# A change to a kernel

A Trainium2 kernel in Tile. Each change is traced through the code before it is run; then its result is given, and at the end why.

## The inputs

From the reference program:

~~~python
D_MODEL = 1024
BATCH = 1
SEQ = 512
DEPTH = 1
GRID_W = 64
CTX_LEN = 256
GLA_HEADS = 4
GLA_DK = 64
GLA_DV = 128
GLA_KEY = GLA_HEADS * GLA_DK
GLA_VAL = GLA_HEADS * GLA_DV
GLA_RANK = 16
GLA_CHUNK = 64
GATE_NORMALIZER = 16.0
POOL_WINDOWS = (2, 4, 8, 16)
POOL_GROUPS = 4
POOL_CH = 128
POOL_WIDTH = POOL_GROUPS * POOL_CH
N_BRANCHES = 2
N_EXPERTS = 16
D_EXPERT = 1024
EC_CAPACITY = 2
EPS = 1e-6
CTX_COLS = (GLA_KEY, GLA_VAL, GLA_RANK, GLA_RANK)
N_CTX_COLS = GLA_KEY + GLA_VAL + 2 * GLA_RANK
ALL_COLS = (N_CTX_COLS, GLA_KEY, GLA_VAL, POOL_WIDTH, N_BRANCHES * D_MODEL)
D_IN = N_CTX_COLS + GLA_KEY + GLA_VAL + POOL_WIDTH + N_BRANCHES * D_MODEL
DEPTH_2 = 2
HEAD_DIM = 64
ROPE_THETA = 10000.0
NORM_EPS = 1e-6
QUERY_BLOCK = 128
N_MEM = 256
SWA_HEADS = 8
SWA_KV_HEADS = 2
SWA_WINDOW = 128
NSA_HEADS = 8
NSA_KV_GROUPS = 2
NSA_CMP_BLOCK = 32
NSA_CMP_STRIDE = 16
NSA_SEL_BLOCK = 64
NSA_N_SEL = 16
NSA_WINDOW = 512
NSA_FORCE_BONUS = 1e4
MLA_HEADS = 8
N_BRANCH = 3
def setup_inputs(seed=0):
    out = dict(first_inputs(seed))
    for name, value in second_inputs(seed + 1).items():
        if name != "x":
            out[name + "_2"] = value
    return out
def setup_inputs(seed=0):
    import zlib
    import numpy as np
    out = dict(_drawn_inputs(seed))
    spreads = {}
    factors = {'ctx': 2.72,
     'c_ctx': 3.761,
     'norm1_g': 6.382,
     'norm2_g': 7.023,
     'b_decay': 6.935,
     'gla_norm_g': 8.0,
     'swa_sinks_2': 5.187,
     'nsa_pe_k_2': 8.0,
     'nsa_pe_v_2': 2.712,
     'mla_q_norm_2': 4.65,
     'mla_kv_norm_2': 2.802,
     'norm_xattn_2': 3.425}
    for name, (base, spread) in spreads.items():
        noise = np.random.default_rng([zlib.crc32(name.encode()), seed]).standard_normal(out[name].shape)
        drawn = base * np.exp(spread * noise) if base else spread * noise
        out[name] = jnp.asarray(drawn.astype(out[name].dtype))
    for name, factor in factors.items():
        out[name] = (out[name] * factor).astype(out[name].dtype)
    return out
~~~

## The kernel

This version passes the check below. Parts that the changes do not touch are left out, as marked.

~~~python
import concourse.bass as bass
import concourse.tile as tile
from concourse import mybir
F32 = mybir.dt.float32
F32R = mybir.dt.float32r
I32 = mybir.dt.int32
U8 = mybir.dt.uint8
AF = mybir.ActivationFunctionType
ALU = mybir.AluOpType
AX = mybir.AxisListType.X
P = 128
T = 512
NT = 4
CT = 256
D = 1024
ND = 8
EPS = 1e-6
NEG = -1e30
class Kern:
    def __init__(self, tc, a, out, probe=None):
        self.tc, self.nc, self.a, self.out = tc, tc.nc, a, out
        self.probe = probe or (lambda *args: None)
    def bank(self, tag, bufs):
        return self.psum.tile([P, 512], F32, tag=tag, name=tag, bufs=bufs)
    def hi_lo(self, src, hi, lo, scale=None):
        nc = self.nc
        if scale is None:
            nc.scalar.copy(hi, src)
            nc.vector.tensor_tensor(lo, src, hi.bitcast(F32), op=ALU.subtract)
        else:
            nc.scalar.activation(hi, src, AF.Copy, scale=scale)
            nc.vector.scalar_tensor_tensor(lo, src, scale, hi.bitcast(F32), op0=ALU.mult, op1=ALU.subtract)
    def wraw(self, src, r0, nk, c0, C):
        raw = self.wp.tile([P, self.WR], F32, tag="wr", name="wr", bufs=self.WRB)
        raw = raw[:, :nk * C].rearrange("p (k c) -> p k c", c=C)
        self.nc.sync.dma_start(raw, src[r0:r0 + nk * P, c0:c0 + C].rearrange("(k p) c -> p k c", p=P))
        return raw
    def wtiles(self, nk, C):
        hi = self.wp.tile([P, self.WR], F32R, tag="wh", name="wh", bufs=self.WHB)
        lo = self.wp.tile([P, self.WR], F32R, tag="wl", name="wl", bufs=self.WHB)
        return tuple(t[:, :nk * C].rearrange("p (k c) -> p k c", c=C) for t in (hi, lo))
    def wload(self, src, r0, nk, c0, C):
        raw = self.wraw(src, r0, nk, c0, C)
        hi, lo = self.wtiles(nk, C)
        self.hi_lo(raw, hi, lo)
        return hi, lo
    def mm3(self, ps, w, x, ks, start=True, stop=True):
        nc = self.nc
        n = len(ks)
        for i, (kw, kx) in enumerate(ks):
            nc.tensor.matmul(ps, w[0](kw), x[0](kx), start=start and i == 0, stop=False)
            nc.tensor.matmul(ps, w[0](kw), x[1](kx), start=False, stop=False)
            nc.tensor.matmul(ps, w[1](kw), x[0](kx), start=False, stop=stop and i == n - 1)
    def proj_T(self, ps, w, c, M, x, n0, N, nk, start=True, stop=True, k0=0):
        self.mm3(
            ps,
            tuple((lambda k, t=t: t[:, k, c:c + M]) for t in w),
            tuple((lambda k, t=t: t[:, k, n0:n0 + N]) for t in x),
            [(k, k0 + k) for k in range(nk)], start, stop,
        )
    def proj_tok(self, ps, w, c, C, x, n0, nk, start=True, stop=True, k0=0):
        nc = self.nc
        for k in range(nk):
            xh, xl = (t[:, k0 + k, n0:n0 + P] for t in x)
            wh, wl = (t[:, k, c:c + C] for t in w)
            nc.tensor.matmul(ps, xh, wh, start=start and k == 0, stop=False)
            nc.tensor.matmul(ps, xh, wl, start=False, stop=False)
            nc.tensor.matmul(ps, xl, wh, start=False, stop=stop and k == nk - 1)
    def sq_acc(self, acc, src, first, N):
        nc = self.nc
        if first:
            nc.scalar.activation(acc, src, AF.Square)
            return
        sq = self.sp.tile([P, 512], F32, tag="tm", name="sq", bufs=5)
        nc.scalar.activation(sq[:, :N], src, AF.Square)
        nc.vector.tensor_tensor(acc, acc, sq[:, :N], op=ALU.add)
    def rstd(self, acc, n, N, dst):
        nc = self.nc
        nt = N // P
        ps = self.bank(self.pst, 2)
        for t in range(nt):
            nc.tensor.matmul(ps[:, t:t + 1], acc[:, t * P:(t + 1) * P], self.ones[:, 0:1], start=True, stop=True)
        v, y, w = (self.sp.tile([P, 4], F32, tag="rs", name="rs", bufs=6)[:, :nt] for _ in range(3))
        nc.vector.tensor_scalar(v, ps[:, :nt], 1.0 / n, EPS, op0=ALU.mult, op1=ALU.add)
# ... lines 85 to 90 left out
        ps = self.bank(self.pst, 2)
        for t in range(nt):
            nc.tensor.matmul(ps[:, t * P:(t + 1) * P], y[:, t:t + 1].to_broadcast([P, P]), self.ident, start=True, stop=True)
        nc.scalar.copy(dst, ps[:, :N])
    def load_T(self, src, ntok, dst):
        nc = self.nc
        nt = ntok // P
        for t in range(nt):
            tm = self.cp.tile([P, D], F32, tag="tm", name="tm", bufs=4)
# ... lines 100 to 103 left out
        for k in range(ND):
            ps = self.bank("t", 2)
            for t in range(nt):
                nc.tensor.transpose(ps[:, t * P:(t + 1) * P], tms[t][:, k * P:(k + 1) * P], self.ident)
            (nc.scalar.copy if k % 2 else nc.vector.tensor_copy)(dst[:, k], ps[:, :ntok])
    def columns(self, name, parts):
        nc = self.nc
        n = sum(v.shape[0] // P for v in parts)
        rows = self.tmp("rows")[:, :P]
        cols = self.cst.tile([P, n], F32, name=name)
        r, offs = 0, []
# ... lines 115 to 119 left out
        ps = self.bank(self.pst, 2)
        nc.tensor.transpose(ps[:, :n], rows[:n, :], self.ident[:n, :n])
        nc.vector.tensor_copy(cols, ps[:, :n])
        return cols, offs
    def run(self):
        tc, nc, a = self.tc, self.nc, self.a
        with tc.tile_pool(name="cst", bufs=1) as self.cst:
            cst = self.cst
            self.pst = "t"
            self.xT = cst.tile([P, ND, T], F32, name="xT")
            self.ident = self.const("k_ident")
            self.ones = cst.tile([P, P], F32, name="ones")
            nc.vector.memset(self.ones, 1.0)
            self.block1()
            self.block2()
    def const(self, name, dt=F32, pool=None):
        src = self.a[name]
        t = (pool or self.cst).tile(list(src.shape), dt, name=name)
        self.nc.gpsimd.dma_start(t, src)
        return t
    def block1(self):
        tc, nc, a = self.tc, self.nc, self.a
        self.WR, self.WRB, self.WHB = 1024, 3, 2
        with tc.tile_pool(name="wp1", bufs=1) as self.wp, tc.tile_pool(name="b1", bufs=1) as self.sp, tc.tile_pool(name="dr1", bufs=1, space=bass.MemoryType.DRAM) as self.dram:
            with tc.tile_pool(name="psA", bufs=1, space=bass.MemoryType.PSUM) as self.psum:
                names = ["norm1_g", "norm2_g", "ada_b", "final_norm_g", "pool_scale", "gla_norm_g", "c", "c_ctx"]
                flat = [a[n] if len(a[n].shape) == 1 else a[n][0] for n in names]
                cols, off = self.columns("cols1", flat)
                self.c1 = {n: cols[:, o:o + v.shape[0] // P] for n, o, v in zip(names, off, flat)}
                self.mixer1()
        self.WR, self.WRB, self.WHB = 1024, 6, 4
        with tc.tile_pool(name="wpm", bufs=1) as self.wp, tc.tile_pool(name="moe", bufs=1) as self.sp:
            self.moe()
    def ada_first(self):
        nc, a, sp = self.nc, self.a, self.sp
        cc = sp.tile([P, 2, ND], F32, name="cc")
        th = sp.tile([P, 2, ND], F32, name="cth")
        for i, n in enumerate(("c", "c_ctx")):
            nc.scalar.activation(th[:, i], self.c1[n], AF.Tanh, scale=0.5)
            nc.vector.scalar_tensor_tensor(cc[:, i], th[:, i], 1.0, self.c1[n], op0=ALU.add, op1=ALU.mult)
        nc.vector.tensor_scalar(cc, cc, 0.5, None, op0=ALU.mult)
        self.cc = cc
        row = self.cp.tile([2, 2048], F32, name="adarow")
        w = a["ada_w"][0]
        for n in range(4):
            ps = self.bank("mm", 3)
            for q in range(4):
                if q % 2:
                    raw = self.wraw(w, q * 256, 2, n * 512, 512)
                else:
                    raw = self.cp.tile([P, 2, 512], F32, tag="aw", name="aw", bufs=3)
                    nc.sync.dma_start(raw, w[q * 256:q * 256 + 256, n * 512:n * 512 + 512].rearrange("(k p) c -> p k c", p=P))
                for i in range(2):
                    k = 2 * q + i
                    nc.tensor.matmul(ps[:2, :], cc[:, :, k], raw[:, i, :], start=k == 0, stop=k == ND - 1)
            nc.vector.tensor_copy(row[:, n * 512:(n + 1) * 512], ps[:2, :])
        ps = self.bank("t", 2)
        for m in range(16):
            nc.tensor.transpose(ps[:, 2 * m:2 * m + 2], row[:, m * P:(m + 1) * P], self.ident[:2, :2])
        ada = self.cst.tile([P, 2, 16], F32, name="ada01")
        b = self.c1["ada_b"][:, 0:16]
        for i in range(2):
            nc.vector.tensor_tensor(ada[:, i], ps[:, 0:32].rearrange("p (m i) -> p i m", i=2)[:, i], b, op=ALU.add)
        for i in range(2):
            s = ada[:, i, 8:16]
            nc.vector.scalar_tensor_tensor(s, s, 1.0, self.c1["norm1_g"], op0=ALU.add, op1=ALU.mult)
        return ada
    def ada_part(self, n):
        nc = self.nc
        w = self.a["ada_w"][0]
        if n == 0:
            self.ada = self.cst.tile([P, 32], F32, name="ada25")
        acc = self.tmp("adaacc")
        for q in range(4):
            raw = self.wraw(w, q * 256, 2, 2048 + n * 512, 512)
            for i in range(2):
                k = 2 * q + i
                if k == 0:
                    nc.vector.tensor_scalar(acc, raw[:, i, :], self.cc[:, 0, k:k + 1], None, op0=ALU.mult)
                else:
                    nc.vector.scalar_tensor_tensor(acc, raw[:, i, :], self.cc[:, 0, k:k + 1], acc, op0=ALU.mult, op1=ALU.add)
        ps = self.bank("t", 2)
        for m in range(4):
            nc.tensor.matmul(ps[:, m:m + 1], acc[:, m * P:(m + 1) * P], self.ones[:, 0:1], start=True, stop=True)
        c = slice(4 * n, 4 * n + 4)
        nc.vector.tensor_tensor(self.ada[:, c], ps[:, 0:4], self.c1["ada_b"][:, 16 + 4 * n:20 + 4 * n], op=ALU.add)
        if n == 1:
            self.gt1 = self.ada[:, 0:8]
        if n == 7:
            ada = self.ada
            self.gt1, self.sh2, self.a2, self.gt2 = (ada[:, 8 * i:8 * i + 8] for i in range(4))
            nc.vector.scalar_tensor_tensor(self.a2, self.a2, 1.0, self.c1["norm2_g"], op0=ALU.add, op1=ALU.mult)
    def modulated(self, x, N, a, sh, hi, lo):
        nc, sp = self.nc, self.sp
        acc = sp.tile([P, 512], F32, tag="acc", name="acc", bufs=1)[:, :N]
        for k in range(ND):
            self.sq_acc(acc, x[:, k], k == 0, N)
        r = sp.tile([P, 512], F32, tag="rstd", name="rstd", bufs=1)[:, :N]
        self.rstd(acc, D, N, r)
        for k in range(ND):
            u = sp.tile([P, 512], F32, tag="tm", name="u", bufs=5)[:, :N]
            nc.vector.scalar_tensor_tensor(u, x[:, k], a[:, k:k + 1], r, op0=ALU.mult, op1=ALU.mult)
            nc.scalar.activation(hi[:, k], u, AF.Identity, bias=sh[:, k:k + 1])
            nc.vector.scalar_tensor_tensor(lo[:, k], u, sh[:, k:k + 1], hi[:, k].bitcast(F32), op0=ALU.add, op1=ALU.subtract)
    def mixer1(self):
        tc, nc, a, sp = self.tc, self.nc, self.a, self.sp
        hx = tuple(sp.tile([P, ND, T], F32R, name=f"hx{i}") for i in range(2))
        og = tuple(sp.tile([P, 4, T], F32R, name=f"og{i}") for i in range(2))
        W = a["w_in"][0]
        self.xd = self.dram.tile([ND, P, T], F32, name="xd")
        self.ud = self.dram.tile([4, P, T], F32, name="ud")
        self.gd = [self.dram.tile([ND, P, T], F32, name=f"gd{j}") for j in range(2)]
        vt = self.xT[:, 0:6]
        with tc.tile_pool(name="gla0", bufs=1) as gp:
            kd = [gp.tile([P, T + CT], F32, name=f"kd{h}") for h in range(4)]
            rT = gp.tile([33, T + CT], F32, name="rT")
            nc.vector.memset(rT[32:33, :], 1.0)
            with tc.tile_pool(name="b1c", bufs=1, side="right") as cp:
                self.cp = cp
                x = cp.tile([P, ND, T], F32, name="x")
                cT = cp.tile([P, ND, CT], F32, name="cT")
                hc = tuple(cp.tile([P, ND, CT], F32R, name=f"hc{i}") for i in range(2))
                self.load_T(a["x"][0], T, x)
                self.load_T(a["ctx"][0], CT, cT)
                ada = self.ada_first()
                self.modulated(x, T, ada[:, 0, 8:16], ada[:, 0, 0:8], *hx)
                self.modulated(cT, CT, ada[:, 1, 8:16], ada[:, 1, 0:8], *hc)
                for k in range(ND):
                    nc.gpsimd.dma_start(self.xd[k], x[:, k])
                self.probe("h1", hx[0][:, 0].bitcast(F32))
                both = ((hx, 0, T), (hc, T, CT))
                w = self.wload(W, 0, ND, 768, 32)
                for x, o, N in both:
                    ps = self.bank("mm", 3)
                    self.proj_T(ps[:32, :N], w, 0, 32, x, 0, N, ND)
                    nc.vector.tensor_copy(rT[0:32, o:o + N], ps[:32, :N])
                for b in range(2):
                    w = self.wload(W, 0, ND, b * P, P)
                    for x, o, N in both:
                        ps = self.bank("mm", 3)
                        self.proj_T(ps[:, :N], w, 0, P, x, 0, N, ND)
                        for s in range(2):
                            src = ps[s * 64:s * 64 + 64, :N]
                            nc.scalar.copy(kd[2 * b + s][0:64, o:o + N], src)
                            nc.vector.tensor_copy(kd[2 * b + s][64:128, o:o + N], src)
                for c in range(2):
                    w = [self.wload(W, q * 512, 4, 256 + c * 256, 256) for q in range(2)]
                    for t in range(6):
                        x, n0 = (hx, t * P) if t < 4 else (hc, (t - 4) * P)
                        ps = self.bank("mm", 3)
                        for q in range(2):
                            self.proj_tok(ps[:, :256], w[q], 0, 256, x, n0, 4, start=q == 0, stop=q == 1, k0=4 * q)
                        (nc.scalar.copy if t % 2 else nc.vector.tensor_copy)(vt[:, t, c * 256:c * 256 + 256], ps[:, :256])
            with tc.tile_pool(name="gla", bufs=1) as gp:
                self.gla(gp, hx, kd, vt, rT, og)
                for c in range(ND):
                    for j in range(2):
                        w = self.wload(W, 0, ND, 2080 + j * D + c * P, P)
                        ps = self.bank("mm", 3)
                        self.proj_T(ps, w, 0, P, hx, 0, T, ND)
                        g = self.gate_tile()
                        nc.scalar.activation(g, ps, AF.Tanh, scale=0.5)
                        nc.sync.dma_start(self.gd[j][c], g)
                    if c < 6:
                        self.ada_part(c)
                    if c % 2:
                        w = self.wload(W, 0, ND, 1568 + (c // 2) * P, P)
                        ps = self.bank("mm", 3)
                        self.proj_T(ps, w, 0, P, hx, 0, T, ND)
                        u = self.gate_tile()
                        nc.scalar.copy(u, ps)
                        nc.sync.dma_start(self.ud[c // 2], u)
                self.probe("free_gla", None)
        with tc.tile_pool(name="pm", bufs=1) as mo:
            pm = tuple(mo.tile([P, 4, T], F32R, name=f"pm{i}") for i in range(2))
            with tc.tile_pool(name="mo", bufs=1) as mo:
                with tc.tile_pool(name="plp", bufs=1, side="right") as pp:
                    self.pool_branch(pp, pm)
                self.mixer1_out(mo, hx, og, pm)
    def gate_tile(self):
        return self.sp.tile([P, T], F32, tag="gate", name="gate", bufs=3)
    def mixer1_out(self, sp, hx, og, pm):
        nc, a = self.nc, self.a
        r2 = self.cst.tile([P, T], F32, name="r2")
        y0 = sp.tile([P, ND, T], F32, name="ya")
        y = hx
        for j, (ww, src) in enumerate((("w_gla_proj", og), ("w_pool_proj", pm))):
            for c in range(ND):
                if j == 0 and c in (2, 5):
                    self.ada_part(6 + c // 5)
                g = self.gate_tile()
                nc.sync.dma_start(g, self.gd[j][c])
                w = self.wload(a[ww][0], 0, 4, c * P, P)
                ps = self.bank("mm", 3)
                self.proj_T(ps, w, 0, P, src, 0, T, 4)
                if j == 0:
                    nc.vector.scalar_tensor_tensor(y0[:, c], g, 1.0, ps, op0=ALU.add, op1=ALU.mult)
                    continue
                t = self.tmp("yt")
                nc.vector.scalar_tensor_tensor(t, g, 1.0, ps, op0=ALU.add, op1=ALU.mult)
                nc.gpsimd.tensor_tensor(t, t, y0[:, c], op=ALU.add)
                self.hi_lo(t, y[0][:, c], y[1][:, c], scale=0.5)
        acc = self.sp.tile([P, 512], F32, tag="acc", name="acc", bufs=1)
        for j in range(ND):
            w = self.wload(a["w_out"][0], 0, ND, j * P, P)
            ps = self.bank("mm", 3)
            self.proj_T(ps, w, 0, P, y, 0, T, ND)
            t = self.tmp("xo")
            nc.sync.dma_start(t, self.xd[j])
            nc.vector.scalar_tensor_tensor(self.xT[:, j], ps, self.gt1[:, j:j + 1], t, op0=ALU.mult, op1=ALU.add)
            self.sq_acc(acc, self.xT[:, j], j == 0, T)
        self.rstd(acc, D, T, r2)
        self.r2 = r2
        self.probe("x1T", self.xT)
    def gla(self, gp, hx, kd, vt, rT, og):
        nc, a, sp = self.nc, self.a, self.sp
        W = a["w_in"][0]
        NC, NX = T // 64, CT // 64
        upb = gp.tile([33, 512], F32, name="upb")
# ... lines 339 to 343 left out
        smask = gp.tile([P, 2, T], U8, name="smask")
# ... lines 345 to 347 left out
        la = gp.tile([P, 6, 512], F32, name="la")
        for t in range(6):
            ps = self.bank("mm", 3)
            nc.tensor.matmul(ps, rT[:, t * P:(t + 1) * P], upb, start=True, stop=True)
            e = gp.tile([P, 512], F32, tag="E", name="e", bufs=2)
# ... lines 353 to 357 left out
        big = lambda tag, bufs=1: gp.tile([P, T], F32, tag=tag, name=tag, bufs=bufs)
        psq = None
        for h in range(4):
            b, s = divmod(h, 2)
            if s == 0:
# ... lines 363 to 366 left out
                for s2 in range(2):
                    qd = gp.tile([P, T], F32, tag="qd", name="qd", bufs=2)
# ... lines 369 to 372 left out
            qd = qs[s]
            hc = slice(h * P, h * P + P)
            q1, q2, k3 = big("q1", 2), big("q2", 2), big("k3", 2)
            k4 = gp.tile([P, T + CT], F32, tag="k4", name="k4", bufs=2)
            dec = gp.tile([P, NC + NX], F32, tag="dec", name="dec", bufs=2)
            for o, n in ((0, NT), (T, 2)):
                N = n * P
# ... lines 380 to 386 left out
                B, E, M = big("B", 2)[:, :N], big("E", 2)[:, :N], big("M", 2)[:, :N]
# ... lines 388 to 391 left out
                for d, last in ((0, 63), (1, 0)):
                    r = slice(64 * d, 64 * d + 64)
                    nc.vector.tensor_copy(dec[r, c0:c0 + 2 * n], E3[r, :, last])
                if o == 0:
                    nc.vector.tensor_tensor(q1, qd, E, op=ALU.mult)
                    for d, mid in ((0, 31), (1, 32)):
                        r = slice(64 * d, 64 * d + 64)
                        nc.vector.tensor_tensor(M3[r], B3[r], B3[r, :, mid:mid + 1].to_broadcast([64, 2 * n, 64]), op=ALU.subtract)
                    E = big("E", 2)[:, :N]
                    nc.scalar.activation(E, M, AF.Exp)
                    nc.vector.tensor_tensor(q2, qd, E, op=ALU.mult)
                    E = big("E", 2)[:, :N]
                    nc.scalar.activation(E, M, AF.Exp, scale=-1.0)
                    nc.vector.tensor_tensor(k3, kd[h][:, 0:T], E, op=ALU.mult)
                    M = big("M", 2)[:, :N]
                    M3 = M.rearrange("p (n c) -> p n c", c=64)
                for d, last in ((0, 63), (1, 0)):
                    r = slice(64 * d, 64 * d + 64)
                    nc.vector.tensor_tensor(M3[r], B3[r, :, last:last + 1].to_broadcast([64, 2 * n, 64]), B3[r], op=ALU.subtract)
                E = big("E", 2)[:, :N]
                nc.scalar.activation(E, M, AF.Exp)
                nc.vector.tensor_tensor(k4[:, o:o + N], kd[h][:, o:o + N], E, op=ALU.mult)
            k4t = gp.tile([P, 6, P], F32, tag="k4t", name="k4t", bufs=1)
            for g, n in ((0, 4), (4, 2)):
                ps = self.bank("t", 2)
                for i in range(n):
                    nc.tensor.transpose(ps[:, i * P:(i + 1) * P], k4[:, (g + i) * P:(g + i + 1) * P], self.ident)
                (nc.scalar.copy if g else nc.vector.tensor_copy)(
                    k4t[:, g:g + n], ps[:, :n * P].rearrange("p (t c) -> p t c", c=P))
            kv = gp.tile([P, NC + NX, P], F32, tag="kv", name="kv", bufs=1)
            kv4 = kv.rearrange("p (t s) c -> p t s c", s=2)
            for t0, n in ((0, 4), (4, 2)):
                for s in range(2):
                    r = slice(64 * s, 64 * s + 64)
                    ps = self.bank("s", 2)
                    for i in range(n):
# ... lines 428 to 430 left out
            S = self.xT[:, 6:8].rearrange("p a (b c) -> p (a b) c", c=P)
            Sc = gp.tile([P, P], F32, tag="Sc", name="Sc", bufs=1)
            def step(dst, src, n, r):
                nc.vector.scalar_tensor_tensor(dst[r], src[r], dec[r, n:n + 1], kv[r, n], op0=ALU.mult, op1=ALU.add)
            seq = []
            for d in range(2):
                r = slice(64 * d, 64 * d + 64)
                cn, xn = list(range(NC, NC + NX)), list(range(NC))
                if d:
# ... lines 440 to 451 left out
            A = None
            for d in range(2):
                ps = self.bank("s", 2)
                r = slice(64 * d, 64 * d + 64)
                for t in range(NT):
                    tt = slice(t * P, (t + 1) * P)
                    nc.tensor.matmul(ps[:, tt], k3[r, tt], q2[r, tt], start=True, stop=True)
                sc = big("A", 2)
# ... lines 460 to 463 left out
                else:
                    A = sc
# ... lines 466 to 472 left out
            for t in range(NT):
                tt = slice(t * P, (t + 1) * P)
                nc.tensor.matmul(ps[:, tt], vt[:, t, hc], A[:, tt], start=True, stop=True)
                for n in (2 * t, 2 * t + 1):
# ... lines 477 to 481 left out
            acc = sp.tile([P, 512], F32, tag="tm", name="oacc", bufs=5)
            nc.scalar.activation(acc, o, AF.Square)
            r = sp.tile([P, 512], F32, tag="rstd", name="rstd", bufs=1)
            self.rstd(acc, P, T, r)
            nc.vector.scalar_tensor_tensor(o, o, self.c1["gla_norm_g"][:, 0:1], r, op0=ALU.mult, op1=ALU.mult)
            nc.vector.tensor_tensor(o, o, sg, op=ALU.mult)
            self.hi_lo(o, og[0][:, h], og[1][:, h], scale=0.5)
    def pool_branch(self, pp, pm):
        nc, a = self.nc, self.a
        rows, cols = self.const("k_prow", pool=pp), self.const("k_pcol", pool=pp)
        for g in range(4):
            box = pp.tile([P, NT, T], F32R, tag="box", name="box", bufs=2)
# ... lines 494 to 498 left out
            icnt = pp.tile([P, T], F32, tag="icnt", name="icnt", bufs=2)
            nc.gpsimd.dma_start(icnt, a["k_icnt"][g:g + 1, :].to_broadcast([P, T]))
            u = pp.tile([P, T], F32, tag="u0", name="u0", bufs=2)
            nc.sync.dma_start(u, self.ud[g])
            pt = self.bank("t", 2)
            for t in range(NT):
                nc.tensor.transpose(pt[:, t * P:(t + 1) * P], u[:, t * P:(t + 1) * P], self.ident)
            ut = [pp.tile([P, T], F32R, tag=f"ut{i}", name="ut", bufs=2) for i in range(2)]
            self.hi_lo(pt, *ut)
            ps = self.bank("s", 2)
            for t in range(NT):
                for i in range(2):
                    nc.tensor.matmul(ps, ut[i][:, t * P:(t + 1) * P], box[:, t], start=t + i == 0, stop=t == NT - 1 and i == 1)
            m = pp.tile([P, T], F32, tag="pmn", name="pmn", bufs=1)
            nc.vector.tensor_tensor(m, ps, icnt, op=ALU.mult)
            nc.vector.tensor_tensor(m, m, u, op=ALU.subtract)
            self.probe(f"pool{g}", m)
            mh = [pp.tile([P, T], F32R, tag=f"mh{i}", name="mh", bufs=2) for i in range(2)]
# ... lines 517 to 519 left out
            self.mm3(ps, tuple((lambda k, t=t: t[:, 0, :]) for t in wg), ((lambda k: mh[0]), (lambda k: mh[1])), [(0, 0)])
            self.hi_lo(ps, pm[0][:, g], pm[1][:, g], scale=self.c1["pool_scale"][:, g:g + 1])
    def moe(self):
        tc, nc, a, sp = self.tc, self.nc, self.a, self.sp
        E, CAP = 16, 64
        cst = self.cst
        xT = self.xT
        hh = [sp.tile([P, NT, D], F32R, name=f"hh{i}") for i in range(2)]
        oh = sp.tile([P, NT, E * CAP], F32R, name="oh")
        ohT = sp.tile([P, E // 2, T], F32R, name="ohT")
        wgt = sp.tile([CAP, E], F32, name="wgt")
        aff = sp.tile([P, NT, E], F32, name="aff")
        with tc.tile_pool(name="moe0", bufs=1) as mp, tc.tile_pool(name="psB", bufs=1, space=bass.MemoryType.PSUM) as self.psum:
            self.sp = sp = mp
            h2 = mp.tile([P, ND, T], F32, name="h2")
            wr = mp.tile([P, ND, E], F32, name="wrt")
# ... lines 536 to 538 left out
            wr2 = mp.tile([P, ND, E], F32, name="wr2")
# ... lines 540 to 546 left out
            lgc = mp.tile([E, 1], F32, name="lgc")
            nc.vector.tensor_copy(lgc, psc[:E, 0:1])
            lg = mp.tile([E, T], F32, name="lg")
            nc.vector.tensor_tensor(lg, psr[:E, :], self.r2[:E, :], op=ALU.mult)
            nc.vector.tensor_scalar(lg, lg, lgc, None, op0=ALU.add)
            for k in range(ND):
                u = self.tmp("u")
                nc.vector.scalar_tensor_tensor(u, xT[:, k], self.a2[:, k:k + 1], self.r2, op0=ALU.mult, op1=ALU.mult)
                nc.scalar.activation(h2[:, k], u, AF.Identity, bias=self.sh2[:, k:k + 1])
            self.probe("h2T", h2)
            ps = self.bank("t", 2)
            for t in range(NT):
                nc.tensor.transpose(ps[:, t * E:(t + 1) * E], lg[:, t * P:(t + 1) * P], self.ident[:E, :E])
            s3 = ps[:, :NT * E].rearrange("p (t e) -> p t e", e=E)
            st = mp.tile([P, 2, NT], F32, name="affst")
# ... lines 562 to 569 left out
            for t in range(NT):
                nc.tensor.transpose(ps[:E, t * P:(t + 1) * P], aff[:, t, :], self.ident)
            aT = mp.tile([E, T], F32, name="aT")
            nc.vector.tensor_copy(aT, ps[:E, :])
            for i in range(CAP // 8):
                m8 = mp.tile([E, 8], F32, tag="m8", name="m8", bufs=2)
# ... lines 576 to 579 left out
            for t in range(NT):
                nc.tensor.transpose(ps[:, t * E:(t + 1) * E], aT[:, t * P:(t + 1) * P], self.ident[:E, :E])
            mk = mp.tile([P, NT, E], F32, name="mk")
            nc.vector.tensor_copy(mk, ps[:, :NT * E].rearrange("p (t e) -> p t e", e=E))
# ... lines 584 to 587 left out
            tot = mp.tile([P, NT, E], F32, name="tot")
            nc.vector.tensor_copy(tot, ps[:, 64:128].rearrange("p (t e) -> p t e", e=E))
            slot = mp.tile([P, NT, E], F32, name="slot")
# ... lines 591 to 601 left out
            for q in range(2):
                for t in range(NT):
                    ps = self.bank("s", 2)
                    for i in range(4):
                        k = 4 * q + i
                        nc.tensor.transpose(ps[:, i * P:(i + 1) * P], h2[:, k, t * P:(t + 1) * P], self.ident)
                    c = slice(q * 512, q * 512 + 512)
                    self.hi_lo(ps, hh[0][:, t, c], hh[1][:, t, c])
        with tc.tile_pool(name="moe1", bufs=1) as mp, tc.tile_pool(name="psC", bufs=1, space=bass.MemoryType.PSUM) as self.psum:
            xg = {}
            def gather(g):
                t4 = [mp.tile([P, 2, ND, P], F32R, tag="xg", name="xg", bufs=3) for _ in range(2)]
# ... lines 614 to 626 left out
            def slots():
                for p in range(E // 2):
                    ps = self.bank("sc", 1)
                    for t in range(NT):
                        nc.tensor.transpose(ps[:, t * P:(t + 1) * P], oh[:, t, p * P:(p + 1) * P].bitcast(F32), self.ident)
                    (nc.scalar.copy if p % 2 else nc.vector.tensor_copy)(ohT[:, p], ps)
                ps = self.bank("sc", 1)
# ... lines 634 to 641 left out
            def product(src, x, tag):
                pss = []
                for h in range(2):
                    ps = self.bank(tag, 2)
                    for q in range(4):
                        whole_words = q == 3
                        w = self.wraw(src, q * 256, 2, h * 512, 512)
                        if not whole_words:
                            w2 = self.wtiles(2, 512)
                            self.hi_lo(w, *w2)
                        for k in range(2):
                            last = q == 3 and k == 1
                            if whole_words:
                                nc.tensor.matmul(ps, x(2 * q + k).bitcast(F32), w[:, k, :], start=False, stop=last)
                                continue
                            for i in range(2):
                                nc.tensor.matmul(ps, x(2 * q + k), w2[i][:, k, :], start=q + k + i == 0, stop=last and i == 1)
                    pss.append(ps)
                return pss
            def whole(ps, tag):
                b = mp.tile([CAP, 512], F32, tag="half", name="half", bufs=2)
                nc.scalar.copy(b, ps[64:128, :])
                s = mp.tile([CAP, 512], F32, tag=tag, name=tag, bufs=2 if tag == "gs" else 1)
                nc.vector.tensor_tensor(s, ps[0:64, :], b, op=ALU.add)
                return s
            aTs, ys = {}, {}
            def up(e):
# ... lines 669 to 671 left out
                for h in range(2):
                    g = whole(gps[h], "gs")
                    u = whole(ups[h], "us")
                    th = mp.tile([CAP, 512], F32, tag="th", name="th", bufs=1)
# ... lines 676 to 678 left out
                    for i in range(4):
                        f = 4 * h + i
                        nc.tensor.transpose(psT[:, f * CAP:(f + 1) * CAP], g[:, i * P:(i + 1) * P], self.ident[:CAP, :CAP])
                t = mp.tile([P, ND, P], F32R, tag="aT", name="aT", bufs=2)
                self.hi_lo(psT.rearrange("p (k s) -> p k s", s=CAP), t[:, :, 0:CAP], t[:, :, CAP:P], scale=0.5)
                aTs[e] = t
            def down(e):
# ... lines 686 to 688 left out
                if s == 0:
                    ys[p] = tuple(mp.tile([P, D], F32R, tag=f"y{i}", name=f"y{i}", bufs=2) for i in range(2))
                r = slice(64 * s, 64 * s + 64)
                for h in range(2):
                    y = whole(yps[h], "gs")
                    c = slice(h * 512, h * 512 + 512)
                    nc.vector.tensor_scalar(y, y, wgt[:, e:e + 1], None, op0=ALU.mult)
                    nc.scalar.copy(ys[p][0][r, c], y)
                    nc.vector.tensor_tensor(ys[p][1][r, c], y, ys[p][0][r, c].bitcast(F32), op=ALU.subtract)
            def scatter(ps_):
                for k in range(ND):
                    ps = self.bank("sc", 1)
                    n = 0
                    for p in ps_:
                        for i in range(2):
                            nc.tensor.matmul(ps, ys[p][i][:, k * P:(k + 1) * P], ohT[:, p, :], start=n == 0, stop=n == 2 * len(ps_) - 1)
                            n += 1
                    nc.vector.scalar_tensor_tensor(xT[:, k], ps, self.gt2[:, k:k + 1], xT[:, k], op0=ALU.mult, op1=ALU.add)
            gather(0)
            for e in range(E + 1):
                if e < E:
                    if e % 4 == 2 and e + 2 < E:
                        gather(e // 4 + 1)
                    up(e)
# ... lines 713 to 719 left out
    def unit(self, name, dt=F32R):
        return self.sp.tile([P, 512], dt, tag="un", name=name, bufs=self.NU)
    def tmp(self, name, dt=F32):
        return self.sp.tile([P, 512], dt, tag="tm", name=name, bufs=5)
    def block2(self):
# ... lines 725 to 727 left out
        with (
            tc.tile_pool(name="cst2", bufs=1) as self.cst,
            tc.tile_pool(name="wp2", bufs=1) as self.wp,
            tc.tile_pool(name="b2", bufs=1) as self.sp,
            tc.tile_pool(name="dr2", bufs=1, space=bass.MemoryType.DRAM) as self.dram,
            tc.tile_pool(name="psD", bufs=1, space=bass.MemoryType.PSUM) as self.psum,
        ):
# ... lines 735 to 738 left out
            for k in range(ND):
                nc.vector.scalar_tensor_tensor(xs[k], xs[k], self.c1["final_norm_g"][:, k:k + 1], r, op0=ALU.mult, op1=ALU.mult)
            self.probe("xb", self.xT)
            for l in range(2):
                self.layer(l)
            self.finish(self.xT, self.cf)
    def constants2(self):
        nc, a, cst = self.nc, self.a, self.cst
        names = ["norm_mix_2", "norm_xattn_2", "norm_mem_2", "norm_ffn_2", "mla_q_norm_2", "mla_kv_norm_2"]
        parts = [a[n][l] for l in range(2) for n in names] + [a["norm_final_2"]]
# ... lines 749 to 754 left out
        self.sink = cst.tile([P, 16], F32, name="sink")
        nc.gpsimd.dma_start(self.sink, a["swa_sinks_2"].rearrange("l h -> (l h)").unsqueeze(0).to_broadcast([P, 16]))
        self.nsink = cst.tile([P, 16], F32, name="nsink")
        nc.vector.tensor_scalar(self.nsink, self.sink, -1.0, None, op0=ALU.mult)
        def rounded(name):
            r = cst.tile([P, 256], F32R, name=name + "r")
            t = self.tmp(name)[:, :256]
            nc.gpsimd.dma_start(t, a[name])
            nc.vector.tensor_copy(r, t)
            return r
        self.identr = cst.tile([P, P], F32R, name="identr")
        nc.vector.tensor_copy(self.identr, self.ident)
        self.mask = rounded("k_mask")
        rot = rounded("k_rot").rearrange("p (n c) -> p n c", c=P)
        self.rot32f = cst.tile([32, 32], F32, name="rot32f")
# ... lines 770 to 778 left out
        BIG = 12582912.0
        self.rope_t = []
        for i in range(2):
# ... lines 782 to 784 left out
            for q, add in ((1, 0.25), (0, 0.0)):
                k = self.tmp("k")
                r = self.tmp("r")
                nc.vector.tensor_scalar(k, ang, 1.0 / (2 * 3.141592653589793), add, op0=ALU.mult, op1=ALU.add)
                nc.vector.tensor_scalar(k, k, BIG, None, op0=ALU.add)
# ... lines 790 to 796 left out
                t = cst.tile([P, T], F32, name=f"rope{i}{q}")
# ... lines 798 to 802 left out
    def norm_units(self, xs, g, n, N=512):
        nc = self.nc
        acc = self.sp.tile([P, 512], F32, tag="acc", name="acc", bufs=1)[:, :N]
        for k, x in enumerate(xs):
            if k == 0:
                nc.scalar.activation(acc, x, AF.Square)
            else:
                sq = self.tmp("sq")[:, :N]
                nc.scalar.activation(sq, x, AF.Square)
                nc.vector.tensor_tensor(acc, acc, sq, op=ALU.add)
        r = self.sp.tile([P, 512], F32, tag="rstd", name="rstd", bufs=1)[:, :N]
        self.rstd(acc, n, N, r)
        if g is None:
            return r
        hi, lo = [], []
        for k, x in enumerate(xs):
            t = self.tmp("nu")
            h, l = self.unit("nh"), self.unit("nl")
            nc.vector.scalar_tensor_tensor(t, x, g[:, k:k + 1], r, op0=ALU.mult, op1=ALU.mult)
# ... lines 822 to 825 left out
    def memory(self):
        nc, a = self.nc, self.a
        self.memd = self.dram.tile([P, 4, 512], F32, name="memd")
        ms = [self.unit("mt", F32) for _ in range(4)]
        for k in range(ND):
            ps = self.bank("mm", 2)
            for t in range(2):
                if k % 4 == 0:
                    tms = tms + [self.unit("mtm", F32)] if t else [self.unit("mtm", F32)]
                    nc.sync.dma_start(tms[t], a["mem_2"][0, t * P:(t + 1) * P, k * P:k * P + 512])
                nc.tensor.transpose(ps[:, t * P:(t + 1) * P], tms[t][:, (k % 4) * P:(k % 4 + 1) * P], self.ident)
            (nc.scalar.copy if k % 2 else nc.vector.tensor_copy)(ms[k // 2][:, (k % 2) * 256:(k % 2) * 256 + 256], ps[:, :256])
        xs = [ms[k // 2][:, (k % 2) * 256:(k % 2) * 256 + 256] for k in range(ND)]
        r = self.norm_units(xs, None, D, 256)
        for i in range(4):
            m3 = ms[i].rearrange("p (k t) -> p k t", k=2)
            nc.vector.tensor_tensor(m3, m3, r.unsqueeze(1).to_broadcast([P, 2, 256]), op=ALU.mult)
            nc.sync.dma_start(self.memd[:, i], ms[i])
    def mmT(self, ps, w, c, M, x, ks, start=True, stop=True, w0=0):
        nc = self.nc
        n = len(ks)
        for i, k in enumerate(ks):
            wh, wl = (t[:, w0 + i, c:c + M] for t in w)
            nc.tensor.matmul(ps, wh, x[0][k], start=start and i == 0, stop=False)
            nc.tensor.matmul(ps, wh, x[1][k], start=False, stop=False)
            nc.tensor.matmul(ps, wl, x[0][k], start=False, stop=stop and i == n - 1)
    def block128(self, src, c0, x, nk=ND, tag="mm"):
        w = self.wload(src, 0, nk, c0, P)
        ps = self.bank(tag, 2)
        self.mmT(ps, w, 0, P, x, range(nk))
        return ps
    def rope(self, ps, i, rows=P):
        nc = self.nc
        cos, sin, rot = self.rope_t[i]
        hi, lo = self.sp.tile([P, 512], F32R, tag="qn", name="qn", bufs=4), self.sp.tile([P, 512], F32R, tag="qn", name="qn", bufs=4)
# ... lines 861 to 863 left out
        nc.tensor.matmul(pr, rot, lo, start=False, stop=True)
        t1, t2 = self.tmp("t1"), self.tmp("t2")
        nc.vector.tensor_tensor(t1, ps, cos, op=ALU.mult)
        nc.vector.tensor_tensor(t2, pr, sin, op=ALU.mult)
        nc.gpsimd.tensor_tensor(t1, t1, t2, op=ALU.add)
        return t1, hi, lo
    def q_stack(self, q, s, scale):
        nc = self.nc
        st = self.unit("qst")
        r, o = slice(64 * s, 64 * s + 64), slice(64 - 64 * s, 128 - 64 * s)
        nc.scalar.activation(st[r], q[r], AF.Copy, scale=scale)
        nc.vector.scalar_tensor_tensor(st[o], q[r], scale, st[r].bitcast(F32), op0=ALU.mult, op1=ALU.subtract)
        return st
    def k_stack(self, k, s):
        nc = self.nc
        kh, kl = self.unit("kh"), self.unit("kl")
        r, o = slice(64 * s, 64 * s + 64), slice(64 - 64 * s, 128 - 64 * s)
        nc.scalar.copy(kh[r], k[r])
        nc.scalar.copy(kh[o], k[r])
        nc.vector.tensor_tensor(kl[r], k[r], kh[r].bitcast(F32), op=ALU.subtract)
        nc.vector.tensor_tensor(kl[o], k[r], kh[r].bitcast(F32), op=ALU.subtract)
        return kh, kl
    def v_stack(self, ps, nt=NT):
# ... lines 887 to 899 left out
    def stats(self, name, n=4):
        return self.sp.tile([P, n], F32, tag=name, name=name, bufs=4)
    def ptile(self, name="p"):
        return self.sp.tile([P, 512], F32, tag="p", name=name, bufs=4)
    def flip(self, blocks):
        nc = self.nc
        n = len(blocks) * P
        pt = self.bank("pt", 2)
        for i, b in enumerate(blocks):
            nc.tensor.transpose(pt[:, i * P:(i + 1) * P], b, self.ident)
        hi = self.sp.tile([P, 512], F32R, tag="ph", name="ph", bufs=3)
        lo = self.sp.tile([P, 512], F32R, tag="pl", name="pl", bufs=3)
        self.hi_lo(pt[:, :n], hi[:, :n], lo[:, :n])
        return hi, lo
    def causal(self, passes, v, O, gate=None, start=True, stop=True):
# ... lines 915 to 917 left out
        for u in range(2):
            for t in (2 * u, 2 * u + 1):
                N = (t + 1) * P
# ... lines 921 to 932 left out
            for t in (2 * u, 2 * u + 1):
                N = (t + 1) * P
# ... lines 935 to 949 left out
    def windowed(self, q, k, v, O, h):
# ... lines 951 to 965 left out
        for t in range(NT):
            N = P if t == 0 else 256
# ... lines 968 to 973 left out
        for t in range(NT):
            N = P if t == 0 else 256
# ... lines 976 to 985 left out
    def combine(self, O, h, oc):
        nc = self.nc
        s = h % 2
        r, o = slice(64 * s, 64 * s + 64), slice(64 - 64 * s, 128 - 64 * s)
        t = self.tmp("cb")
        nc.scalar.copy(t[r], O[o])
        nc.vector.tensor_tensor(oc[r], O[r], t[r], op=ALU.add)
    def heads(self, each):
        out = ([], [])
        oc = None
        for h in range(8):
            O = self.bank("o", 2)
            each(h, O)
            if h % 2 == 0:
                oc = self.sp.tile([P, 512], F32, tag="oc", name="oc", bufs=2)
# ... lines 1001 to 1008 left out
    def layer(self, l):
        nc, a, xT, g = self.nc, self.a, self.xT, self.g2[l]
        W = a["w_in_2"][l]
        xs = [xT[:, k] for k in range(ND)]
        h = self.norm_units(xs, g["norm_mix_2"], D)
        xd = self.dram.tile([ND, P, 512], F32, name=f"xd{l}")
# ... lines 1015 to 1021 left out
        def swa(hd, O):
            if hd % 2 == 0:
                q = self.rope(self.block128(W, hd * 64, h), 0)[0]
                for s in range(2):
                    qs[hd + s] = self.q_stack(q, s, 0.125)
            self.windowed(qs.pop(hd), ks[hd // 4], va[hd // 4], O, l * 8 + hd)
# ... lines 1028 to 1051 left out
        latd = self.dram.tile([5, P, 512], F32, name=f"lat{l}")
# ... lines 1053 to 1074 left out
        for b in (1, 2):
            d = self.dram.tile([ND, P, 512], F32, name=f"gd{l}{b}")
# ... lines 1077 to 1079 left out
        def stored(d):
            def load(c):
                t = self.sp.tile([P, 512], F32, tag="gt", name="gl", bufs=3)
                nc.sync.dma_start(t, d[c])
                return t
            return load
# ... lines 1086 to 1092 left out
        def mla(hd, O):
            if hd % 4 == 0:
                self.mla_heads(l, hd, ql, kl, kp, hq)
            (qh, ql_), (kh, kl_), v = hq.pop(hd)
            self.causal([(qh[0:96], kh[0:96]), (qh[0:96], kl_[0:96]), (ql_[0:96], kh[0:96])], v, O)
# ... lines 1098 to 1111 left out
    def gate(self, W, h, b, c):
        t = self.sp.tile([P, 512], F32, tag="gt", name="gt", bufs=3)
        self.nc.scalar.activation(t, self.block128(W, 2744 + b * D + c * P, h), AF.Tanh, scale=0.5)
        return t
    def branch(self, l, b, gate, o):
        nc, xT = self.nc, self.xT
        W = self.a[("w_br_a_2", "w_br_b_2", "w_br_c_2")[b]][l]
# ... lines 1119 to 1134 left out
    def misc(self, W, h):
        nc = self.nc
        raw = self.wp.tile([P, self.WR], F32, tag="wr", name="wr", bufs=self.WRB)[:, :512].rearrange("p (k c) -> p k c", c=64)
        for c0, c1, s0 in ((0, 32, 2712), (32, 56, 2048)):
            nc.sync.dma_start(raw[:, :, c0:c1], W[:, s0:s0 + c1 - c0].rearrange("(k p) c -> p k c", p=P))
        nc.gpsimd.memset(raw[:, :, 56:64], 0.0)
        w = self.wp.tile([P, self.WR], F32R, tag="wh", name="wh", bufs=self.WHB).rearrange("p (k c) -> p k c", c=P)
        self.hi_lo(raw, w[:, :, 0:64], w[:, :, 64:128])
        ps = self.bank("mm", 2)
# ... lines 1144 to 1152 left out
        gate = self.sp.tile([P, NT, 24], F32, tag="ng", name="ng", bufs=1)
# ... lines 1154 to 1167 left out
    def compress(self, l, W, h):
        nc, a = self.nc, self.a
        bd = [[self.sp.tile([P, 64], F32R, tag=f"bd{g}{z}", name="bd", bufs=1) for z in range(2)] for g in range(2)]
# ... lines 1171 to 1175 left out
        for i in range(2):
            ps = self.block128(W, 1280 + i * P, h)
            x = self.sp.tile([P, 528], F32, tag="cx", name="cx", bufs=1)
# ... lines 1179 to 1185 left out
            w2 = self.sp.tile([64, 64], F32, tag="w2", name="w2", bufs=2)
# ... lines 1187 to 1190 left out
            z = self.sp.tile([64, 65], F32, tag="cz", name="cz", bufs=2)
            th = self.sp.tile([64, 64], F32, tag="cth", name="cth", bufs=2)
# ... lines 1193 to 1210 left out
    def cmp_probs(self, ps, gate, gr):
        nc = self.nc
        B = [P, NT, 4, 32]
# ... lines 1214 to 1229 left out
    def mla_heads(self, l, h0, ql, kl, kp, out):
# ... lines 1231 to 1238 left out
        ps = self.bank("mm", 2)
        self.mmT(ps, wpe, 0, P, ql, range(3))
        q = self.rope(ps, 1)[0]
        pe = self.sp.tile([P, 512], F32R, tag="qn", name="peh", bufs=4), self.sp.tile([P, 512], F32R, tag="qn", name="pel", bufs=4)
# ... lines 1243 to 1253 left out
        raw = self.wraw(a["mla_w_kv_b_2"][l], 0, 2, h0 * P, 512)
# ... lines 1255 to 1277 left out
    def mem_kv(self, l):
        nc, a, g = self.nc, self.a, self.g2[l]["norm_mem_2"]
        W = a["w_xkv_2"][l]
# ... lines 1281 to 1309 left out
    def cross(self, l, kv):
# ... lines 1311 to 1314 left out
        for hd in range(4):
# ... lines 1316 to 1341 left out
            O = self.bank("o", 2)
# ... lines 1343 to 1355 left out
    def ffn(self, l):
        nc, a, xT = self.nc, self.a, self.xT
        F = 2816
# ... lines 1359 to 1381 left out
    def finish(self, x, g):
        nc, sp = self.nc, self.sp
        acc = sp.tile([P, 512], F32, tag="acc", name="acc", bufs=1)
        for k in range(ND):
            self.sq_acc(acc, x[:, k], k == 0, T)
        r = sp.tile([P, 512], F32, tag="rstd", name="rstd", bufs=1)
# ... lines 1388 to 1398 left out
def constants():
# ... lines 1400 to 1435 left out
    return {
# ... lines 1437 to 1446 left out
        "k_iota": np.tile(np.arange(1, 65, dtype=f), (P, 1)),
        "k_sut": (i[:, None] < i[None, :]).astype(f),
    }
def kernel(**inputs):
# ... lines 1451 to 1455 left out
    for name, v in {**inputs, **constants()}.items():
        v = np.ascontiguousarray(v)
        arrays[f"in_{name}"] = v
        aps[name] = nc.dram_tensor(f"in_{name}", v.shape, mybir.dt.from_np(v.dtype), kind="ExternalInput").ap()
    out = nc.dram_tensor("out_0", (1, T, D), F32, kind="ExternalOutput").ap()
# ... lines 1461 to 1465 left out
~~~

## The check

Each version is built for the chip and then run in the instruction-level simulator with its race detector on. The run must end, and the outputs must be finite and agree with the reference within bounds. A version can fail by a data race, a semaphore race, a deadlock, NaN or inf, wrong values, a read of memory that it has not written, or a refusal by the build. The simulator fills memory that was never written with NaN and refuses most reads of bytes that still belong to an earlier tile. Tile gives a tile its slot at its first write; tiles of one tag take their slots in the order in which the code first writes them, while other ready work may be reordered; a deadlock over slots is found when the kernel is built. The race detector takes semaphore waits and drains, with what follows from them, as order. Queue order serves between TensorE's matmuls and transposes, except in the row-tile case below; on another engine it does not order a compute instruction's write after an earlier compute instruction's read, whatever the distance. It also counts as data races, when nothing orders them, two engines on one PSUM bank and 32-partition quadrant, reads included; two matmuls from different row tiles of one tiling mode into one bank and quadrant; and two Pool instructions in which different Q7 cores both read or both write the same 16 partitions, the cores being counted from each operand's start partition. A wait on an engine's compute instruction covers its earlier compute instructions. Most reads of SBUF or PSUM bytes last written under another tensor's name are refused, padding included.

## Change 1, to the kernel above

~~~diff
--- before.py
+++ after.py
@@ -184,14 +184,15 @@
             s = ada[:, i, 8:16]
             nc.vector.scalar_tensor_tensor(s, s, 1.0, self.c1["norm1_g"], op0=ALU.add, op1=ALU.mult)
         return ada
-    def ada_part(self, n):
+    def ada_part(self, n, sp):
         nc = self.nc
         w = self.a["ada_w"][0]
         if n == 0:
             self.ada = self.cst.tile([P, 32], F32, name="ada25")
-        acc = self.tmp("adaacc")
+        acc = sp.tile([P, 512], F32, tag="adaacc", name="adaacc", bufs=2)
         for q in range(4):
-            raw = self.wraw(w, q * 256, 2, 2048 + n * 512, 512)
+            raw = sp.tile([P, 2, 512], F32, tag="aw", name="aw", bufs=3)
+            nc.sync.dma_start(raw, w[q * 256:q * 256 + 256, 2048 + n * 512:2560 + n * 512].rearrange("(k p) c -> p k c", p=P))
             for i in range(2):
                 k = 2 * q + i
                 if k == 0:
@@ -253,7 +254,9 @@
                     ps = self.bank("mm", 3)
                     self.proj_T(ps[:32, :N], w, 0, 32, x, 0, N, ND)
                     nc.vector.tensor_copy(rT[0:32, o:o + N], ps[:32, :N])
+                self.ada_part(0, cp)
                 for b in range(2):
+                    self.ada_part(1 + b, cp)
                     w = self.wload(W, 0, ND, b * P, P)
                     for x, o, N in both:
                         ps = self.bank("mm", 3)
@@ -263,6 +266,7 @@
                             nc.scalar.copy(kd[2 * b + s][0:64, o:o + N], src)
                             nc.vector.tensor_copy(kd[2 * b + s][64:128, o:o + N], src)
                 for c in range(2):
+                    self.ada_part(3 + c, cp)
                     w = [self.wload(W, q * 512, 4, 256 + c * 256, 256) for q in range(2)]
                     for t in range(6):
                         x, n0 = (hx, t * P) if t < 4 else (hc, (t - 4) * P)
@@ -280,8 +284,6 @@
                         g = self.gate_tile()
                         nc.scalar.activation(g, ps, AF.Tanh, scale=0.5)
                         nc.sync.dma_start(self.gd[j][c], g)
-                    if c < 6:
-                        self.ada_part(c)
                     if c % 2:
                         w = self.wload(W, 0, ND, 1568 + (c // 2) * P, P)
                         ps = self.bank("mm", 3)
@@ -305,8 +307,8 @@
         y = hx
         for j, (ww, src) in enumerate((("w_gla_proj", og), ("w_pool_proj", pm))):
             for c in range(ND):
-                if j == 0 and c in (2, 5):
-                    self.ada_part(6 + c // 5)
+                if j == 0 and c in (1, 3, 5):
+                    self.ada_part(5 + c // 2, sp)
                 g = self.gate_tile()
                 nc.sync.dma_start(g, self.gd[j][c])
                 w = self.wload(a[ww][0], 0, 4, c * P, P)
~~~

### Trace

1. The diff, hunk by hunk.
 - `ada_part(self, n, sp)`: `acc` moves from `self.tmp` (pool `b1`, tag `tm`) to the passed pool, tag `adaacc`, `bufs=2`, 2048 bytes per slot. `raw` moves from `self.wraw` (pool `wp1`, tag `wr`) to tag `aw`, `bufs=3`, 4096 bytes per slot, with its own `nc.sync.dma_start`.
 - `mixer1`: part 0 runs after the `rT` projection, parts 1 and 2 in the `b` loop, and 3 and 4 in the `c` loop. All take `cp`, the `b1c` pool.
 - The `if c < 6: self.ada_part(c)` in the gla loop goes.
 - `mixer1_out`: `c in (1, 3, 5)` calls `ada_part(5 + c // 2, sp)`, where `sp` is the pool `mo`.

2. Is every part computed exactly once? The early calls give 0, then 1+0 and 1+1, then 3+0 and 3+1, which is 0 to 4. The late calls give 5+0, 5+1 and 5+2, which is 5 to 7. Part 0 comes first and creates `self.ada`; part 7 comes last and slices `gt1`, `sh2`, `a2` and `gt2`. `self.gt1` is first read in the `w_out` loop, after both projection loops. The columns written are `4 * n` to `4 * n + 4`, covering 0 to 31 of the 32. This is complete.

3. Is the new slice the same data? The old column start was `2048 + n * 512` with width 512. The new slice is `2048 + n * 512:2560 + n * 512`, again 512 wide, over rows `q * 256` to `q * 256 + 256`. The view gives [128, 2, 512], matching `raw`. For n = 7 the columns are 5632 to 6144, the end of the 48 * 128 columns that `ada_b` implies. The values agree.

4. Are the operands legal and already written? `self.cc` is set in `ada_first`, before part 0. `self.c1["ada_b"]` is set in `block1`. `acc` is first written by `tensor_scalar` at k = 0 and then updated over its full 512 columns. VectorE reads and writes SBUF, and the matmul reads `acc` and `self.ones` from SBUF. The bank comes from `self.bank("t", 2)`, a tag with the same two slots elsewhere in `psA`. Tile supplies the waits between TensorE and the VectorE read of `ps[:, 0:4]`. Nothing here is illegal.

5. Do slots turn over? Each part takes four `aw` slots in turn out of three, and each is released after its two VectorE reads. `ada_first` uses the same tag with the same shape `[P, 2, 512]`, and its consuming matmuls come earlier. `adaacc` alternates between two slots, released by the four matmuls. No held tile depends on a later one, so no slot cycle appears.

6. Space now. `b1c` is already a large pool, and it gains a tag. Its `aw` slots exist already, so only `adaacc` is new: 2 * 2048 = 4096 bytes. Does that fit? The passing version must be added in bytes per partition.
 - `cst`: `xT` 8 * 512 * 4 = 16384; `ident` 512; `ones` 512; `cols1` has 8 + 8 + 48 + 8 + 4 + 1 + 8 + 8 = 93 columns, 372 bytes; `ada01` 128; `ada25` 128; `r2` 2048. Sum 20084.
 - `wp1`: `wr` 3 * 4096 = 12288; `wh` 8192; `wl` 8192. Sum 28672.
 - `b1`: `hx` 32768; `og` 16384; `tm` 5 * 2048 = 10240; `rs` 6 * 16 = 96; `acc` 2048; `rstd` 2048; `gate` 6144; `cc` and `cth` 128. Sum 69856.
 - `gla0`: `kd` 4 * 768 * 4 = 12288; `rT` 3072. Sum 15360.
 - `b1c`: `x` 16384; `cT` 8192; `hc` 2 * 8192 = 16384; `tm` 4 * 4096 = 16384; `adarow` 2048 * 4 = 8192, reserved on every partition although it has two rows; `aw` 12288. Sum 77824.
 Total before the change: 20084 + 28672 + 69856 + 15360 + 77824 = 211796 bytes.

7. The limit: the Trainium skill's page on SBUF gives 224 KiB active per partition on trn2, less 16 KiB of DMA-descriptor scratch, about 208 KiB usable. That is 229376 - 16384 = 212992 bytes. The passing version leaves 1196 bytes, consistent with it building. Adding 4096 gives 215892, which is 2900 bytes too much.

8. Does any part of that sum not count at that moment? `b1c` is opened inside `gla0`, which is inside `b1`, `wp1` and `cst`, all still open. The pool `gla` opens only after `b1c` closes and was not counted. The pools `pm`, `mo` and `plp` open later and were not counted either. `r2` is written later but belongs to `cst`; dropping its 2048 bytes still leaves 213844, over the limit. `og` and `gate` are first written after `b1c` closes, but they are tiles of `b1`, whose region lies below `gla0` and must be reserved while it is open. Left-out lines of `load_T`, `columns` and `mixer1` could only add tiles, not remove printed ones.

9. Could `adaacc` share bytes with another tag? Without `offset=`, slots are shared only within one tag. In `cp` the tags are `tm`, `aw` and the default names; `adaacc` is its own. The old `self.tmp` ring in `b1` stays at five slots because other callers use it, and `wr` stays at three for `wload`. Nothing shrinks to repay the 4096 bytes.

10. The second place: pool `mo` gains `aw` 12288 and `adaacc` 4096 beside `ya` 16384, while `plp` is open on the right inside it. Below lie 118612 (`cst`, `wp1`, `b1`) and `pm` 16384; with `mo` 32768 the left side is 167764. The printed `plp` tiles are `box` 16384, `icnt` 4096, `u0` 4096, `ut` 8192, `pmn` 2048 and `mh` 8192, 43008 in all, reaching 210772 before `rows` and `cols`. Those constants' shapes are left out, so this total stays open; it is at best another tight spot.

11. Weighing: the part numbering, the slices, the slot order and the operands hold. The `b1c` region does not: about 215892 bytes are asked for where about 208 KiB are usable, on every schedule and before anything runs. The forecast is that allocation fails in the build for lack of SBUF space. The remaining doubt is whether the usable limit is slightly larger than the stated approximate figure.

Verdict before the run: the build refuses it (chance of passing: 8 in 100).

### Result

The version was refused by the build.

~~~text
ValueError: Not enough space for pool "b1c" with 80 kb per partition, max_allocated=0 in MemoryType.SB. There was 76.90625 kb per partition left
  Pool allocated at kernel.py:238
  line 1464, in kernel: Kern(tc, aps, out).run()
  line 126, in run: with tc.tile_pool(name="cst", bufs=1) as self.cst:
~~~

## Trying a fix

Steps 6 to 8 found this fault: pool "b1c" now asks for 80 kb, the old 77824 bytes (76 kb) plus 4096 for `adaacc`, against 76.90625 kb left, so even one `adaacc` buffer would not fit. The five-slot `tm` ring can carry `acc` as before. Step 10's unproved room beside `plp` needs the same care.

~~~diff
--- before.py
+++ after.py
@@ -190,5 +190,5 @@
         if n == 0:
             self.ada = self.cst.tile([P, 32], F32, name="ada25")
-        acc = sp.tile([P, 512], F32, tag="adaacc", name="adaacc", bufs=2)
+        acc = self.tmp("adaacc")
         for q in range(4):
             raw = sp.tile([P, 2, 512], F32, tag="aw", name="aw", bufs=3)
@@ -298,8 +298,9 @@
                 with tc.tile_pool(name="plp", bufs=1, side="right") as pp:
                     self.pool_branch(pp, pm)
-                self.mixer1_out(mo, hx, og, pm)
+                with tc.tile_pool(name="adw", bufs=1, side="right") as ap:
+                    self.mixer1_out(mo, ap, hx, og, pm)
     def gate_tile(self):
         return self.sp.tile([P, T], F32, tag="gate", name="gate", bufs=3)
-    def mixer1_out(self, sp, hx, og, pm):
+    def mixer1_out(self, sp, ap, hx, og, pm):
         nc, a = self.nc, self.a
         r2 = self.cst.tile([P, T], F32, name="r2")
@@ -309,5 +310,5 @@
             for c in range(ND):
                 if j == 0 and c in (1, 3, 5):
-                    self.ada_part(5 + c // 2, sp)
+                    self.ada_part(5 + c // 2, ap)
                 g = self.gate_tile()
                 nc.sync.dma_start(g, self.gd[j][c])
~~~

`b1c` returns to 76 kb, under the 76.90625 kb left. The late `aw` tiles take 12288 bytes in a pool opened after `plp` closes, whose printed tiles alone held 43008, so `mo` keeps its old size. The `tm` ring served `acc` before the change and nothing in `ada_part` holds a second `tm` tile. The remaining risk is a scheduling or race fault in the moved loads that the refusal hid; it looks small. Chance of passing: 88 in 100.

The patched version passed the check.

The patched version passed, so the build now finds room for `b1c` and for the later pools; it was not run on a chip. The patch cures the fault. It gives up `adaacc` as a ring of its own: `acc` again shares the five `tm` slots. No run tested the `adw` hunks alone, so it is not shown that `mo` had too little room without them.

## Why change 1 failed

The rule comes from the message: a pool must fit in what the open pools leave, and `cst`, `wp1`, `b1` and `gla0` are open around `b1c`. Before the change `b1c` fitted by 928 bytes if the same space was left, because `acc` came from `tm` in `b1`, whose five slots stand in any case. `aw` costs nothing new in `b1c`, because `ada_first` already uses that tag with three slots.

On a chip. The build refuses this version, so no program exists and nothing reaches a chip.

The trace in hindsight. The forecast was right. Steps 6 and 7 decided it. Step 7's margins are off: "2900 bytes too much" is 3168 by the message, and "leaves 1196 bytes" becomes 928. The 268 bytes lie in what stands below `b1c` or in the exact limit; small-tile padding or left-out tiles are likely, not shown. The result settles step 11's doubt about a larger limit. Step 8 speaks of left-out lines of `mixer1`, but that function is printed whole; its conclusion stands. Step 10 rested on left-out shapes and stays open: the patched version takes the late `aw` out of `mo` and opens its pool after `plp` closes, so its pass does not test that total.

To carry over. When a change adds a tile to a pool, or moves one there, add up that pool in bytes per partition, each tag's largest tile times its `bufs` and a tile of few rows at its full row length, against what the open pools leave.
